# A change to a kernel

A Trainium2 kernel in Tile. Each change is traced through the code before it is run; then its result is given, and at the end why.

## The inputs

From the reference program:

~~~python
D_MODEL = 1024
BATCH = 1
SEQ = 512
DEPTH = 2
N_A_LAYERS = DEPTH // 2
N_B_LAYERS = DEPTH - N_A_LAYERS
D_FF = 2816
EPS = 1e-6
NEG = -1e30
M_HEADS = 8
M_DV = D_MODEL // M_HEADS
M_DQK = M_DV // 2
M_CHUNK = 64
N_QH = 16
N_KVH = 4
HEAD_DIM = 64
CMP_BLOCK = 32
CMP_STRIDE = 16
CMP_HIDDEN = 256
SEL_BLOCK = 64
SEL_TOPK = 16
WINDOW = 512
Q_BLOCK = 64
FORCE_SCORE = 1e4
kernel_name = "yoco_mlstm_nsa_macaron"
_drawn_inputs = setup_inputs
def setup_inputs(seed: int = 0) -> dict:
    key = jax.random.key(seed)
    k = jax.random.split(key, 20)
    f32 = jnp.float32
    def w(kk, shape, fan_in):
        return jax.random.normal(kk, shape, f32) * fan_in ** -0.5
    def gain(kk, shape):
        return 1.0 + 0.02 * jax.random.normal(kk, shape, f32)
    a_in = 2 * M_HEADS * M_DQK + M_HEADS * M_DV + 2 * M_HEADS + D_MODEL
    b_in = N_QH * HEAD_DIM + 3 * N_QH
    nb = jax.random.normal(k[6], (N_A_LAYERS, 2, M_HEADS), f32)
    return {
        "x": jax.random.normal(k[0], (BATCH, SEQ, D_MODEL), f32),
        "ffn_norm": gain(k[1], (DEPTH, 2, D_MODEL)),
        "ffn_w_in": w(k[2], (DEPTH, 2, D_MODEL, 2 * D_FF), D_MODEL),
        "ffn_w_out": w(k[3], (DEPTH, 2, D_FF, D_MODEL), D_FF),
        "mix_norm": gain(k[4], (DEPTH, D_MODEL)),
        "a_w_in": w(k[5], (N_A_LAYERS, D_MODEL, a_in), D_MODEL),
        "a_b_if": jnp.stack([-1.0 + 0.1 * nb[:, 0], 3.0 + 0.5 * nb[:, 1]], axis=1),
        "a_g_head": gain(k[7], (N_A_LAYERS, M_HEADS, M_DV)),
        "a_w_out": w(k[8], (N_A_LAYERS, M_HEADS * M_DV, D_MODEL), M_HEADS * M_DV),
        "kv_norm": gain(k[9], (D_MODEL,)),
        "kv_w": w(k[10], (D_MODEL, 6 * N_KVH * HEAD_DIM), D_MODEL),
        "cmp_pe": 0.02 * jax.random.normal(k[11], (2, CMP_BLOCK, HEAD_DIM), f32),
        "cmp_w1": w(k[12], (2, CMP_BLOCK * HEAD_DIM, CMP_HIDDEN), CMP_BLOCK * HEAD_DIM),
        "cmp_w2": w(k[13], (2, CMP_HIDDEN, HEAD_DIM), CMP_HIDDEN),
        "k_norm": gain(k[14], (3, HEAD_DIM)),
        "b_w_in": w(k[15], (N_B_LAYERS, D_MODEL, b_in), D_MODEL),
        "b_q_norm": gain(k[16], (N_B_LAYERS, HEAD_DIM)),
        "b_w_out": w(k[17], (N_B_LAYERS, N_QH * HEAD_DIM, D_MODEL), N_QH * HEAD_DIM),
    }
def setup_inputs(seed=0):
    import zlib
    import numpy as np
    out = dict(_drawn_inputs(seed))
    spreads = {}
    factors = {'ffn_norm': 3.202,
     'a_g_head': 5.597,
     'kv_norm': 8.0,
     'cmp_pe': 8.0,
     'k_norm': 8.0,
     'b_q_norm': 8.0}
    for name, (base, spread) in spreads.items():
        noise = np.random.default_rng([zlib.crc32(name.encode()), seed]).standard_normal(out[name].shape)
        drawn = base * np.exp(spread * noise) if base else spread * noise
        out[name] = __import__('jax').numpy.asarray(drawn.astype(out[name].dtype))
    for name, factor in factors.items():
        out[name] = (out[name] * factor).astype(out[name].dtype)
    return out
~~~

## The kernel

This version passes the check below. Parts that the changes do not touch are left out, as marked.

~~~python
from collections import deque
from contextlib import ExitStack
import numpy as np
import concourse.bass as bass
import concourse.tile as tile
from concourse import mybir
F32 = mybir.dt.float32
F32R = mybir.dt.float32r
BF16 = mybir.dt.bfloat16
I32 = mybir.dt.int32
AF = mybir.ActivationFunctionType
ALU = mybir.AluOpType
AX = mybir.AxisListType
PSUM = bass.MemoryType.PSUM
P = 128
T = 512
D = 1024
KB = D // P
FF = 2816
FB = FF // P
BIG = 7
THIRDS = ((0, 8), (8, 15), (15, 22))
ORDER = (0, 2, 4, 6, 1, 3, 5, 7)
WINO = (0, 1, 3)
RAW1, RAW2, SUM1, SUM2 = range(4)
H = 8
EPS = 1e-6
NEG = -1e30
NTB = T // P
QH, KVH, HD = 16, 4, 64
CW = 32
NCMP = 31
BANK = ((0, 0), (1, 0), (2, 0), (1, 384))
SEG = tuple(512 * b + c for b, c in BANK)
G_FFN, G_MIX, G_KV, G_HEAD, G_K, G_Q, G_PE, G_BIF, G_N = 0, 32, 48, 56, 64, 67, 68, 100, 102
C_ID, C_CAUS, C_CAUST, C_CMP, C_BD, C_BD2, C_MASKG, C_SEL, C_N = 0, 128, 256, 384, 512, 640, 642, 644, 652
def run(gen):
    for _ in gen:
        pass
def weave(main, fill, ratio):
    due = 0.0
    for _ in main:
        due += ratio
        while due >= 1.0:
            due -= 1.0
            next(fill, None)
class Steps:
    def __init__(self, gen):
        self.gen, self.may, self.due = gen, next(gen), 0.0
    def step(self):
        if self.may is None or not self.may():
            return False
        self.may = next(self.gen, None)
        return True
    def steps(self, ratio):
        self.due = min(self.due + ratio, 3.0)
        while self.due >= 1.0 and self.step():
            self.due -= 1.0
class Dry:
    def __call__(self, *a, **k):
        return self
    __getattr__ = __getitem__ = __enter__ = __call__
    def __exit__(self, *a):
        return False
class Net:
    def __init__(self, ctx, tc, a, order=None):
        self.tc, self.nc, self.a, self.ctx = tc, tc.nc, a, ctx
        pool = lambda name, **k: ctx.enter_context(tc.tile_pool(name=name, **k))
        self.const = pool("const", bufs=1)
        self.hp = pool("h", bufs=1)
        self.wp = pool("w", bufs=3)
        self.sp = pool("stat", bufs=1)
        self.order = None if order is None else deque(order)
        self.asked = []
        self.ready = deque()
        self.units = {}
        self.fp = None
    def stage_x(self, ctx, tc):
        self.xp = ctx.enter_context(tc.tile_pool(name="x", bufs=8, reuse_waits="tile"))
    def load_weight(self):
        nc = self.nc
        name, idx = self.order.popleft()
        if name == "ffn_w":
            self.ready.append(((name, idx), self.load_forms(*idx)))
            return
        ap = self.a[name][idx] if idx else self.a[name]
        o = 1
        if len(ap.shape) == 4:
            p, o, n, m = ap.shape
        else:
            p, n, m = ap.shape
        w = o * n * m
        raw = self.wp.tile([P, 1024], F32, name="wraw", tag="wraw", bufs=2)
        if o == 1:
            nc.sync.dma_start(raw[:p, :w].rearrange("p (n m) -> p n m", m=m), ap)
        else:
            nc.sync.dma_start(raw[:p, :w].rearrange("p (o n m) -> p o n m", o=o, m=m), ap)
        hi = self.wp.tile([P, 1024], F32R, name="whi", tag="whi")
        lo = self.wp.tile([P, 1024], F32R, name="wlo", tag="wlo")
        for c in (slice(0, w // 2), slice(w // 2, w)) if name[0] in "mkc" else (slice(0, w),):
            nc.scalar.activation(hi[:p, c], raw[:p, c], AF.Copy)
            nc.vector.tensor_tensor(lo[:p, c], raw[:p, c], hi[:p, c].bitcast(F32), op=ALU.subtract)
        v = lambda t: t[:p, :w].rearrange("p (n m) -> p n m", m=m)
        self.ready.append(((name, idx), (v(hi), v(lo))))
    def fetch(self, i, p):
        nc, fp = self.nc, self.fp
        a, b = self.a["ffn_in"][i, p], self.a["ffn_in"][i, FB + p]
        raw = fp.tile([P, 2, 4, P], F32, name="uraw", tag="uraw", bufs=2)
        last = fp.tile([P, 4, P], F32, name="ulast", tag="ulast", bufs=2)
        S = fp.tile([P, 4, 4, P], F32, name="usum", tag="usum", bufs=2)
        nc.sync.dma_start(raw.rearrange("p c n m -> p (c n) m"), a)
        nc.sync.dma_start(S[:, 0], b[:, :4])
        nc.sync.dma_start(last, b[:, 4:])
        self.units[i, p] = raw, last, S, b
    def load_forms(self, i, p, group):
        nc, fp = self.nc, self.fp
        if (i, p) not in self.units:
            self.fetch(i, p)
        raw, last, S, b = self.units[i, p]
        fl = lambda t: t.rearrange("p c n m -> p (c n m)")
        if group == RAW1:
            src = fl(raw)
            nc.scalar.activation(S[:, 2], raw[:, 0], AF.Copy, scale=-1.0)
            nc.gpsimd.dma_start(S[:, 0], b[:, 4:], accum_op=ALU.add)
            nc.gpsimd.dma_start(S[:, 2], b[:, :4], accum_op=ALU.add)
        elif group == RAW2:
            src = last.rearrange("p n m -> p (n m)")
        elif group == SUM1:
            nc.vector.tensor_tensor(S[:, 1], S[:, 0], raw[:, 0], op=ALU.subtract)
            src = fl(S[:, :2])
        else:
            nc.vector.tensor_tensor(S[:, 3], raw[:, 1], S[:, 1], op=ALU.subtract)
            src = fl(S[:, 2:])
        w = src.shape[1]
        if group == RAW2:
            hi, lo = (fp.tile([P, w], F32R, name=f"u{n}", tag=f"u{n}", bufs=2) for n in ("hi", "lo"))
        else:
            hi, lo = (self.wp.tile([P, 1024], F32R, name=f"w{n}", tag=f"w{n}") for n in ("hi", "lo"))
        self.split(src, hi, lo)
        if group == RAW1 and p + 1 < FB:
            self.fetch(i, p + 1)
        v = lambda t: t.rearrange("p (c n m) -> p c n m", n=4, m=P)
        return v(hi), v(lo)
    def weight(self, name, *idx, ahead=2):
        self.asked.append((name, idx))
        if self.order is None:
            return self.nc, self.nc
        while self.order and len(self.ready) < 1 + ahead and (self.order[0][0] != "ffn_w" or self.fp is not None):
            self.load_weight()
        key, w = self.ready.popleft()
        assert key == (name, idx)
        return w
    def strip(self, w, k):
        return w[0][:, k, :], w[1][:, k, :]
    def mm(self, out, lhsT, rhs, start, stop):
        self.nc.tensor.matmul(out, lhsT, rhs, start=start, stop=stop)
    def mm3(self, out, l, r, start, stop):
        self.mm(out, l[0], r[0], start, False)
        self.mm(out, l[0], r[1], False, False)
        self.mm(out, l[1], r[0], False, stop)
    def split(self, src, hi, lo):
        self.nc.scalar.activation(hi, src, AF.Copy)
        self.nc.vector.tensor_tensor(lo, src, hi.bitcast(F32), op=ALU.subtract)
    def setup(self):
        nc, a, c = self.nc, self.a, self.const
        self.h = [self.hp.tile([P, T], F32, name=f"h{b}") for b in range(KB)]
        self.g = c.tile([P, G_N], F32, name="gains")
        nc.sync.dma_start(self.g, a["gains"])
        self.cst = c.tile([P, C_N], F32, name="cst")
# ... lines 170 to 173 left out
        self.ones = c.tile([P, 1], F32, name="ones")
        nc.vector.memset(self.ones, 1.0)
        nc.scalar.activation(c.tile([P, 1], F32, name="warm"), self.ones[:, :1], AF.Copy)
    def norm_in(self, gcol, ssq=True, loaded=False, forms=None):
        nc = self.nc
        x, acc = [], []
        if ssq:
            acc = [self.sp.tile([P, T], F32, name=f"ssq{i}", tag=f"ssq{i}") for i in range(2)]
        def parts(b):
            hi = self.xp.tile([P, T], F32R, name="xhi", tag="xhi")
            lo = self.xp.tile([P, T], F32R, name="xlo", tag="xlo")
            g = self.g[:, gcol + b:gcol + b + 1]
            nc.scalar.activation(hi, self.h[b], AF.Copy, scale=g)
            nc.vector.scalar_tensor_tensor(lo, self.h[b], g, hi.bitcast(F32), op0=ALU.mult, op1=ALU.subtract)
            x.append((hi, lo))
        held = {}
        def pair_forms(b):
            t = held[b] = forms.tile([P, T], F32, name="xg", tag="xg", bufs=2)
            nc.scalar.activation(t, self.h[b], AF.Copy, scale=self.g[:, gcol + b:gcol + b + 1])
            if b % 2 == 0:
                return
            one, two, n = held[b - 1], t, T // 2
            F, G = (forms.tile([P, T], F32, name=f"f{c}", tag=f"f{c}", bufs=2) for c in "tu")
            hi = forms.tile([P, 7, n], F32R, name="fhi", tag="fhi", bufs=4)
            lo = forms.tile([P, 7, n], F32R, name="flo", tag="flo", bufs=4)
            sub = lambda o, l, r: nc.vector.tensor_tensor(o, l, r, op=ALU.subtract)
            fl = lambda t: t.rearrange("p f n -> p (f n)")
            self.split(one[:, :n], hi[:, 0], lo[:, 0])
            self.split(two, fl(hi[:, 1:3]), fl(lo[:, 1:3]))
            sub(F[:, :n], one[:, n:], one[:, :n])
            sub(F[:, n:], two[:, n:], F[:, :n])
            self.split(F, fl(hi[:, 3:5]), fl(lo[:, 3:5]))
            sub(G[:, :n], one[:, n:], two[:, n:])
            sub(G[:, n:], two[:, :n], F[:, n:])
            self.split(G, fl(hi[:, 5:]), fl(lo[:, 5:]))
            x.append((hi, lo))
        if forms is not None:
            parts = pair_forms
        def squares(b):
            t = acc[b // 4]
            if b % 4 == 0:
                nc.scalar.activation(t, self.h[b], AF.Square)
            else:
                sq = self.sp.tile([P, T], F32, name="sq", tag="sq", bufs=2)
                nc.scalar.activation(sq, self.h[b], AF.Square)
                (nc.gpsimd if b < 4 else nc.vector).tensor_tensor(t, t, sq, op=ALU.add)
        for b in range(KB):
            parts(b)
            if ssq and not loaded:
                squares(b)
        if ssq and loaded:
            for b in range(KB):
                squares(b)
        if ssq:
            nc.vector.tensor_tensor(acc[1], acc[1], acc[0], op=ALU.add)
        return x, acc[-1] if acc else None
    def rsqrt(self, pool, out, v, tag):
        nc = self.nc
        TS, STT = nc.vector.tensor_scalar, nc.vector.scalar_tensor_tensor
        t = pool.tile([P, out.shape[1]], F32, name="rq", tag=tag, bufs=2)
        y, ti = out.bitcast(I32), t.bitcast(I32)
        TS(ti, v.bitcast(I32), 1, None, op0=ALU.logical_shift_right)
        TS(y, ti, -1.0, float(0x5F3759DF), op0=ALU.mult, op1=ALU.add)
        for _ in range(3):
            nc.vector.tensor_tensor(t, out, out, op=ALU.mult)
            STT(t, t, -0.5, v, op0=ALU.mult, op1=ALU.mult)
            STT(out, t, 1.5, out, op0=ALU.add, op1=ALU.mult)
    def rstd_columns(self, acc, cp):
        for tb in range(NTB):
            self.mm(cp[:, tb:tb + 1], acc[:, tb * P:(tb + 1) * P], self.ones[:, :1], True, True)
        v = self.sp.tile([P, NTB], F32, name="rv", tag="rv")
        self.nc.vector.tensor_scalar(v, cp[:, :NTB], 1.0 / D, EPS, op0=ALU.mult, op1=ALU.add)
        rc = self.sp.tile([P, NTB], F32, name="rc", tag="rc")
        self.rsqrt(self.sp, rc, v, "rt")
        return rc, v
    def rstd_rows(self, rc, ps):
        for tb in range(NTB):
            self.mm(ps[:, tb * P:(tb + 1) * P], rc[:, tb:tb + 1].to_broadcast([P, P]), self.ident, True, True)
        r = self.sp.tile([P, T], F32, name="r", tag="r")
        self.nc.scalar.copy(r, ps)
        return r
    def head_scale(self, pool, cv, sq, var, n):
        nc = self.nc
        for tb in range(NTB):
            self.mm(cv[:, tb, :], sq[:, tb * P:(tb + 1) * P], self.cst[:, C_BD2:C_BD2 + 2], True, True)
        cs = pool.tile([P, NTB, 2], F32, name="cs", tag="cs", bufs=2)
        nc.vector.scalar_tensor_tensor(cs, var[:, :, None].to_broadcast([P, NTB, 2]), n * EPS, cv, op0=ALU.mult, op1=ALU.add)
        c = pool.tile([P, NTB, 2], F32, name="c", tag="c", bufs=KB)
        fl = lambda t: t.rearrange("p t h -> p (t h)")
        self.rsqrt(pool, fl(c), fl(cs), "cq")
        return c
    def ffn(self, i, r=None):
        nc, tc = self.nc, self.tc
        wino = i in WINO
        TT = nc.vector.tensor_tensor
        N = T // 2
        with ExitStack() as ctx:
            pp = ctx.enter_context(tc.tile_pool(name=f"fps{i}", bufs=8 if wino else 6, space=PSUM, reuse_waits="tile"))
            gp = ctx.enter_context(tc.tile_pool(name=f"fg{i}", bufs=8, reuse_waits="tile"))
            if wino:
                self.fp = gp
            else:
                self.stage_x(ctx, tc)
            x, ssq = self.norm_in(G_FFN + i * KB, r is None, i == 0, gp if wino else None)
            ps_mm = lambda: pp.tile([P, T], F32, name="pmm", tag="mm")
            def keep(t):
                hi = gp.tile([P, T], F32R, name="ghi", tag="ghi")
                lo = gp.tile([P, T], F32R, name="glo", tag="glo")
                self.split(t, hi, lo)
                gs.append((hi, lo))
            def gate(pa, pb):
                t = gp.tile([P, T], F32, name="ft", tag="ft", bufs=2)
                u = gp.tile([P, T], F32, name="fu", tag="fu", bufs=2)
                TT(t, pa, r, op=ALU.mult)
                nc.scalar.activation(t, t, AF.Silu)
                TT(u, pb, r, op=ALU.mult)
                TT(t, t, u, op=ALU.mult)
                keep(t)
            def unit(p):
                half = lambda n: gp.tile([P, N], F32, name=n, tag=n, bufs=2)
                def product(ps, w, c, f):
                    for k in range(4):
                        l = w[0][:, c, k, :], w[1][:, c, k, :]
                        self.mm3(ps, l, (x[k][0][:, f, :], x[k][1][:, f, :]), k == 0, k == 3)
                        yield
                def add(o, l, r, eng=nc.vector):
                    eng.tensor_tensor(o, l, r, op=ALU.add)
                P1, P2, P6, P7, P5, P3, P4 = [c for b in (ps_mm() for _ in range(4)) for c in (b[:, :N], b[:, N:])][:7]
                t = gp.tile([P, T], F32, name="ft", tag="ft", bufs=2)
                u = gp.tile([P, T], F32, name="fu", tag="fu", bufs=2)
                p1, p5, u2, u3 = (half(n) for n in ("p1", "p5", "u2", "u3"))
                w = self.weight("ffn_w", i, p, RAW1)
                yield from product(P1, w, 0, 0)
                nc.scalar.copy(p1, P1)
                yield from product(P2, w, 1, 1)
                add(t[:, :N], p1, P2)
                w = self.weight("ffn_w", i, p, RAW2)
                yield from product(P4, w, 0, 6)
                w = self.weight("ffn_w", i, p, SUM1)
                yield from product(P6, w, 1, 4)
                add(u2, p1, P6)
                yield from product(P5, w, 0, 3)
                nc.scalar.copy(p5, P5)
                w = self.weight("ffn_w", i, p, SUM2)
                yield from product(P7, w, 0, 5)
                add(u3, u2, P7)
                add(u[:, :N], u3, P4)
                add(u2, u2, p5, nc.gpsimd)
                add(u[:, N:], u3, p5, nc.gpsimd)
                yield from product(P3, w, 1, 2)
                add(t[:, N:], u2, P3)
                late.append((t, u))
            def gate_unit(t, u):
                TT(t, t, r, op=ALU.mult)
                nc.gpsimd.tensor_tensor(u, u, r, op=ALU.mult)
                nc.scalar.activation(t, t, AF.Silu)
                TT(t, t, u, op=ALU.mult)
                keep(t)
            def pair(p):
                w2 = self.weight("ffn_in", i, p), self.weight("ffn_in", i, FB + p)
                ps = ps_mm(), ps_mm()
                order = [(k, j) for j in range(2) for k in range(KB)]
                if p == 0:
                    order.sort()
                for k, j in order:
                    self.mm3(ps[j], self.strip(w2[j], k), x[ORDER[k]], k == 0, k == KB - 1)
                    yield
                late.append(ps)
            for k0, k1 in THIRDS:
                gs, late = [], []
                for p in range(k0, k1):
                    for n, _ in enumerate(unit(p) if wino else pair(p)):
                        if p == 1 and n == KB and r is None:
                            r = self.rstd_rows(rc, ps_mm())
                        yield
                    if p == 0 and r is None:
                        rc, _ = self.rstd_columns(ssq, ps_mm())
                    if p > 0:
                        while late:
                            (gate_unit if wino else gate)(*late.pop(0))
                n = k1 - k0
                for m in range(0, KB, 2):
                    w2 = [self.weight("ffn_out", i, m + j, slice(None), slice(k0, k1)) for j in range(2)]
                    po = [ps_mm() for _ in range(2)]
                    order = [(k, j) for j in range(2) for k in range(n)]
                    if m == 0:
                        order.sort()
                    for k, j in order:
                        self.mm3(po[j], self.strip(w2[j], k), gs[k], k == 0, k == n - 1)
                        yield
                    for j in range(2):
                        h = self.h[m + j]
                        nc.vector.scalar_tensor_tensor(h, po[j], 0.5, h, op0=ALU.mult, op1=ALU.add)
            self.fp = None
    def mlstm(self):
        nc, tc = self.nc, self.tc
        TT, STT, TS = nc.vector.tensor_tensor, nc.vector.scalar_tensor_tensor, nc.vector.tensor_scalar
        with ExitStack() as ctx:
            pp = ctx.enter_context(tc.tile_pool(name="mps", bufs=1, space=PSUM, reuse_waits="tile"))
            mp = ctx.enter_context(tc.tile_pool(name="ms", bufs=1, reuse_waits="tile"))
            ps_mm = lambda: pp.tile([P, T], F32, name="pmm", tag="mm", bufs=2)
            ps_nm = lambda: pp.tile([P, T], F32, name="pnm", tag="nm", bufs=1)
            row = lambda n, tag, bufs=1: mp.tile([H, T], F32, name=n, tag=tag, bufs=bufs)
            self.stage_x(ctx, tc)
            x, ssq = self.norm_in(G_MIX)
            sel = mp.tile([40, H, P], F32R, name="sel")
            nc.gpsimd.tensor_copy(sel, self.cst[:40, C_SEL:C_SEL + H][:, :, None].to_broadcast([40, H, P]))
            hot = mp.tile([P, 80], F32, name="hot")
            nc.gpsimd.memset(hot, 0.0)
            nc.gpsimd.memset(hot[:, 39:40], 1.0)
            def pair(name, src):
                t = mp.tile([40, T], F32R, name=name, tag="rows", bufs=2)
                nc.gpsimd.memset(t.bitcast(F32), 0.0)
                nc.scalar.activation(t[:H], src, AF.Copy)
                TT(t[32:], src, t[:H].bitcast(F32), op=ALU.subtract)
                return t
            w = self.weight("m_gate")
            pg = ps_mm()
            for k in range(KB):
                self.mm3(pg[:40], self.strip(w, k), x[k], k == 0, k == KB - 1)
            qk, v, sig, num, dm, y = {}, {}, {}, {}, {}, {}
            rc, _ = self.rstd_columns(ssq, ps_nm())
            def gates():
                bif = self.g[:H, G_BIF:G_BIF + 2]
# ... lines 398 to 415 left out
                um = mp.tile([40, T], F32, name="um", tag="tmp", bufs=3)
# ... lines 417 to 426 left out
                uc = mp.tile([P, NTB, H], F32, name="uc")
                nc.scalar.copy(uc, up[:, :, :H])
                e2 = mp.tile([P, NTB, H], F32, name="e2")
                nc.scalar.activation(e2, up[:, :, 32:], AF.Exp, scale=-2.0)
                return nM, uc, e2
            def project_qk(half):
                for j in range(2):
                    for kind in range(2):
# ... lines 435 to 439 left out
                        s = mp.tile([P, T], F32, name="qks", tag="tmp", bufs=3)
# ... lines 441 to 444 left out
                        hi = mp.tile([P, T], F32R, name="qkh", tag="qk", bufs=8)
                        lo = mp.tile([P, T], F32R, name="qkl", tag="qk", bufs=8)
                        self.split(s, hi, lo)
                        qk[kind, 2 * half + j] = (hi, lo)
            def project_v(half):
                ps = [pp.tile([P, T], F32, name="vps", tag="S", bufs=3) for _ in range(3)] + [ps_mm()]
# ... lines 451 to 458 left out
                for tb in range(NTB):
                    hi = mp.tile([P, T], F32R, name="vh", tag="v", bufs=8)
                    lo = mp.tile([P, T], F32R, name="vl", tag="v", bufs=8)
# ... lines 462 to 464 left out
            def project_og():
                for m in range(KB):
                    w = self.weight("m_og", m)
                    ps = ps_mm()
                    for k in range(KB):
                        self.mm3(ps, self.strip(w, k), x[k], k == 0, k == KB - 1)
                        yield
                    s = mp.tile([P, T], F32, name="sig", tag="sig", bufs=8)
                    TT(s, ps, r, op=ALU.mult)
                    sig[m] = s
            def decay(h):
                nm = ps_nm()
                self.mm(nm, sel[:, h, :], nM, True, True)
                E = mp.tile([P, 1280], F32, name="E", tag="big", bufs=BIG)
                dg = mp.tile([P, NTB, P], F32, name="dg", tag="tmp", bufs=3)
# ... lines 480 to 487 left out
            def heads(half):
                first = 4 * half
                E = decay(first)
                d = dm[half] = pp.tile([40, T], F32, name="dm", tag="dm", bufs=1)
                for h in range(first, first + 4):
# ... lines 493 to 495 left out
                    S = [pp.tile([P, T], F32, name="S", tag="S", bufs=3) for _ in range(3)]
# ... lines 497 to 502 left out
                    hi = mp.tile([P, 1280], F32R, name="Wh", tag="big", bufs=BIG)
                    lo = mp.tile([P, 1280], F32R, name="Wl", tag="big", bufs=BIG)
# ... lines 505 to 511 left out
                    pn = pp.tile([P, T], F32, name="pn", tag="pn", bufs=1)
# ... lines 513 to 519 left out
                    n = mp.tile([P, T], F32, name="num", tag="num", bufs=5)
                    nc.scalar.copy(n, pn)
                    sq = mp.tile([P, T], F32, name="sqn", tag="tmp", bufs=3)
# ... lines 523 to 527 left out
                    E = nE
                    yield
            def finish(half):
                d = dm[half]
                s = mp.tile([40, T], F32, name="ds", tag="tmp", bufs=3)
# ... lines 533 to 536 left out
                dc = mp.tile([P, NTB, H], F32, name="dc", tag="dc", bufs=2)
                cf = mp.tile([P, NTB, H], F32, name="cf", tag="cf", bufs=2)
# ... lines 539 to 549 left out
                for h in range(4 * half, 4 * half + 4):
# ... lines 551 to 555 left out
                    hi = self.xp.tile([P, T], F32R, name="yhi", tag="xhi")
                    lo = self.xp.tile([P, T], F32R, name="ylo", tag="xlo")
                    self.split(n, hi, lo)
                    y[h] = (hi, lo)
                    yield
            def project_out(half):
                for m2 in range(4):
                    w = self.weight("m_out", half, m2)
                    for j in range(2):
                        ps = ps_mm()
                        for k in range(4):
                            self.mm3(ps, self.strip(w, 4 * j + k), y[4 * half + k], k == 0, k == 3)
                            yield
                        hh = self.h[2 * m2 + j]
                        TT(hh, ps, hh, op=ALU.add)
# ... lines 571 to 588 left out
    def kv(self):
        nc, tc = self.nc, self.tc
        TT, STT, TS = nc.vector.tensor_tensor, nc.vector.scalar_tensor_tensor, nc.vector.tensor_scalar
        self.kept = ExitStack()
        kvp = self.kept.enter_context(tc.tile_pool(name="kv", bufs=1, reuse_waits="tile"))
        self.K = [kvp.tile([P, 2, T], F32R, name=f"K{h}") for h in range(KVH)]
        self.V = [kvp.tile([P, 2 * KVH, 2 * HD], F32R, name=f"V{tb}") for tb in range(NTB)]
        self.KC = kvp.tile([P, KVH, CW], F32R, name="KC")
        self.VC = kvp.tile([P, KVH, 2, 2 * HD], F32R, name="VC")
        late = ExitStack()
        lp = late.enter_context(tc.tile_pool(name="cs", bufs=1, side="right", reuse_waits="tile"))
        lpp = late.enter_context(tc.tile_pool(name="cps", bufs=1, side="right", space=PSUM, reuse_waits="tile"))
        aux = lambda shape: lpp.tile(shape, F32, name="paux", tag="aux", bufs=2)
        A = [lp.tile([P, KVH, T], F32, name=f"A{kind}") for kind in range(2)]
        with ExitStack() as ctx:
            pp = ctx.enter_context(tc.tile_pool(name="kps", bufs=1, space=PSUM, reuse_waits="tile"))
            mp = ctx.enter_context(tc.tile_pool(name="ks", bufs=1, reuse_waits="tile"))
            ps_mm = lambda: pp.tile([P, T], F32, name="pmm", tag="mm", bufs=6)
            self.stage_x(ctx, tc)
            x, ssq = self.norm_in(G_KV)
            def take(b, ps):
# ... lines 610 to 616 left out
                sq = mp.tile([P, T], F32, name="ksq", tag="ksq", bufs=2)
                nc.scalar.activation(sq, ps, AF.Square)
                f = self.head_scale(mp, aux([P, NTB, 2]), sq, var, HD)
                fb = mp.tile([P, NTB, 2, HD], F32, name="kfb", tag="ksq", bufs=2)
# ... lines 621 to 625 left out
                kn = mp.tile([P, T], F32, name="kn", tag="kn", bufs=2)
                nc.scalar.copy(kn, fp)
                STT(kn, ps, self.g[:, G_K + 1 + br:G_K + 2 + br], kn, op0=ALU.mult, op1=ALU.mult)
                for j in range(2):
                    K = self.K[2 * (b % 2) + j]
# ... lines 631 to 656 left out
            for tb in range(NTB):
                pv = ps4[tb].rearrange("p (h d) -> p h d", d=HD)
                V = self.V[tb]
                nc.scalar.activation(V[:, :, :HD], pv, AF.Copy, scale=rc[:, tb:tb + 1])
                STT(V[:, :, HD:], pv, rc[:, tb:tb + 1], V[:, :, :HD].bitcast(F32), op0=ALU.mult, op1=ALU.subtract)
        def compress():
            n = KVH * NCMP
            for kind in range(2):
                av = A[kind].rearrange("p h (c s) -> p s h c", s=16)
                hp = aux([P, 256])
                for half in range(2):
                    F = lp.tile([P, 8, KVH, NCMP], F32, name="F", tag="F", bufs=1)
# ... lines 669 to 671 left out
                    Fh = lp.tile([P, 8, n], F32R, name="Fh", tag="Fh", bufs=1)
                    Fl = lp.tile([P, 8, n], F32R, name="Fl", tag="Fl", bufs=1)
# ... lines 674 to 681 left out
                hid = lp.tile([P, 256], F32, name="hid", tag="hid")
# ... lines 683 to 688 left out
                ht = lp.tile([P, 2, KVH, rep, CW], F32, name="ht", tag="F")
# ... lines 690 to 693 left out
                hh = lp.tile([P, 2, KVH, rep * CW], F32R, name="hh", tag="Fh")
                hl = lp.tile([P, 2, KVH, rep * CW], F32R, name="hl", tag="Fl")
                self.split(ht.rearrange("p k h g c -> p k h (g c)"), hh, hl)
                yield
                if kind == 0:
# ... lines 699 to 703 left out
                    sq, f, kn = (lp.tile([P, P], F32, name=nm, tag=nm) for nm in ("csq", "cf", "ckn"))
# ... lines 705 to 711 left out
                    kh = lp.tile([P, P], F32R, name="ckh", tag="ckh")
                    nc.scalar.activation(kh, kn, AF.Copy)
                    KC = self.KC.rearrange("p h c -> p (h c)")
# ... lines 715 to 717 left out
                else:
# ... lines 719 to 724 left out
                    vm = lp.tile([64, KVH, 2, HD], F32, name="vm", tag="F")
                    TT(vm, vp[:, :, None, :].to_broadcast([64, KVH, 2, HD]),
                       self.cst[:64, C_MASKG:C_MASKG + 2][:, None, :, None].to_broadcast([64, KVH, 2, HD]), op=ALU.mult)
                    for i in range(2):
                        V = self.VC[64 * i:64 * i + 64]
# ... lines 730 to 734 left out
    def nsa(self):
        nc, tc = self.nc, self.tc
        TT, STT, TS = nc.vector.tensor_tensor, nc.vector.scalar_tensor_tensor, nc.vector.tensor_scalar
        with ExitStack() as ctx:
            pp = ctx.enter_context(tc.tile_pool(name="nps", bufs=1, space=PSUM, reuse_waits="tile"))
            mp = ctx.enter_context(tc.tile_pool(name="ns", bufs=1, reuse_waits="tile"))
            ps_mm = lambda: pp.tile([P, T], F32, name="pmm", tag="S", bufs=5)
            ps_t = lambda: pp.tile([P, T], F32, name="pt", tag="pt", bufs=2)
            ps_s = lambda: pp.tile([P, T], F32, name="S", tag="S", bufs=5)
            self.stage_x(ctx, tc)
            x, ssq = self.norm_in(G_MIX + KB)
            identb = mp.tile([P, P], BF16, name="identb")
            nc.gpsimd.tensor_copy(identb, self.ident)
            causb = mp.tile([P, 2, P], BF16, name="causb")
            nc.gpsimd.tensor_copy(causb, self.cst[:, C_CAUS:C_CAUS + P][:, None, :].to_broadcast([P, 2, P]))
            cmpb = mp.tile([P, NTB, 2, CW], BF16, name="cmpb")
# ... lines 751 to 754 left out
            def project_q(b):
# ... lines 756 to 760 left out
                sq = self.sp.tile([P, T], F32, name="qsq", tag="sq", bufs=2)
                nc.scalar.activation(sq, ps, AF.Square)
                qs = self.sp.tile([P, T], F32, name="qs", tag=f"ssq{b % 2}")
                nc.scalar.activation(qs, ps, AF.Copy, scale=gq)
                for j in range(2):
                    s, e = slice(64 * j, 64 * j + 64), slice(64 - 64 * j, 128 - 64 * j)
                    hi = mp.tile([P, T], F32R, name="qh", tag="q", bufs=8)
                    lo = mp.tile([P, T], F32R, name="ql", tag="q", bufs=8)
# ... lines 769 to 775 left out
                cn[b] = mp.tile([P, NTB, 2], F32, name="cn", tag="cn", bufs=KB)
                TS(cn[b], c[b], -1.0, None, op0=ALU.mult)
                yield
            def gates():
# ... lines 780 to 785 left out
                sg = self.sp.tile([P, T], F32, name="sg", tag="sq", bufs=2)
# ... lines 787 to 793 left out
            def compressed(b):
# ... lines 795 to 804 left out
                st = lambda n: mp.tile([P, NTB, 2], F32, name=n, tag=n, bufs=2)
# ... lines 806 to 809 left out
                p = mp.tile([P, NTB, 2, CW], F32, name="cp", tag="cp", bufs=2)
# ... lines 811 to 822 left out
                t = cw[b] = mp.tile([P, T], F32R, name="ct", tag="ct", bufs=1)
                self.split(pt[:64], t[:64], t[64:])
            ROW = (0, 128, 384, 768)
            def head(h):
# ... lines 827 to 829 left out
                def weights(tb, brs):
                    n, m = (tb + 1) * P, len(brs)
                    for br in brs:
                        if pr[br] is None:
                            pr[br] = mp.tile([P, 1280], F32, name="pr", tag="pr", bufs=4)
                    ts, bs = slice(tb * P, n), slice(brs[0], brs[-1] + 1)
                    S = ps_s().rearrange("p (b n) -> p b n", b=m)
# ... lines 837 to 839 left out
                    small = lambda name: mp.tile([P, 2], F32, name=name, tag=name, bufs=8)
# ... lines 841 to 852 left out
                def front():
                    for tb, brs in ((3, (0,)), (3, (1,)), (2, (0,)), (2, (1,)), (1, (0, 1)), (0, (0, 1))):
                        yield lambda: h // 2 < qdone[0] and all(read[br] >= h - 1 for br in brs)
                        weights(tb, brs)
                def back():
                    po = pp.tile([P, T], F32, name="po", tag="o", bufs=1)
# ... lines 859 to 861 left out
                    started[0] += 1
                    def apply(group, at, hi, lo):
                        for (br, sb), c0 in zip(group, at):
                            n = T - sb * P
                            for part in (hi, lo):
                                self.mm(po[:, sb * P:], self.V[sb][:, br * KVH + g, :], part[:, c0:c0 + n], False,
                                        group is groups[-1] and part is lo)
                    for group in groups:
# ... lines 870 to 876 left out
                        hi = mp.tile([P, T], F32R, name="pth", tag="pth", bufs=3)
                        lo = mp.tile([P, T], F32R, name="ptl", tag="ptl", bufs=3)
# ... lines 879 to 888 left out
                    if j == 0:
                        o[b] = mp.tile([P, T], F32, name="o", tag="o", bufs=8)
                    t = self.sp.tile([HD, T], F32, name="ot", tag="sq", bufs=2)
# ... lines 892 to 895 left out
            def project_out(half):
                for k in range(4 * half, 4 * half + 4):
                    hi = self.xp.tile([P, T], F32R, name="ohi", tag="xhi")
                    lo = self.xp.tile([P, T], F32R, name="olo", tag="xlo")
# ... lines 900 to 910 left out
            def fills():
                for b in range(2, KB):
                    q = project_q(b)
                    for _ in range(KB):
                        next(q)
                        yield lambda: True
                    yield lambda: fronted[0] >= 2 * b - 2
                    run(q)
                    qdone[0] = b + 1
                for _ in out0:
                    yield lambda: True
            def all_fronts():
                for h in range(QH):
                    if h % 2 == 0:
                        yield from compressed(h // 2)
                    f, backs[h] = head(h)
                    yield from f
                    fronted[0] = h + 1
# ... lines 929 to 934 left out
            gate = mp.tile([P, NTB, 3 * QH], F32, name="gate")
# ... lines 936 to 953 left out
    def store(self):
        for b in range(KB):
            (self.nc.sync if b % 2 else self.nc.scalar).dma_start(self.a["out"][b * P:(b + 1) * P, :], self.h[b])
STAGES = ("ffn0", "mlstm", "ffn1", "kv", "ffn2", "nsa", "ffn3")
def trace(tc, a, order, stages):
    with ExitStack() as ctx:
        net = Net(ctx, tc, a, order)
# ... lines 961 to 976 left out
def body(tc, a, stages=STAGES):
    trace(tc, a, trace(Dry(), Dry(), None, stages), stages)
def blocks(w):
    k, m = w.shape
    return np.ascontiguousarray(w.reshape(k // P, P, m // P, P).transpose(2, 1, 0, 3))
def columns(w):
    k, m = w.shape
    return np.ascontiguousarray(w.reshape(k // P, P, m).transpose(1, 0, 2))
def halves(w):
    w = w.reshape(2, 4, P, 4, 2, P).transpose(0, 3, 2, 4, 1, 5)
    return np.ascontiguousarray(w).reshape(2, 4, P, KB, P)
# ... lines 988 to 999 left out
    for part in range(2):
        c[32 * part:32 * part + H, C_SEL:C_SEL + H] = np.eye(H)
    return c
def layout(inputs):
# ... lines 1004 to 1011 left out
    for j in range(3):
        g[:, G_K + j] = np.tile(f["k_norm"][j], 2)
    g[:, G_Q] = np.tile(f["b_q_norm"][0], 2)
# ... lines 1015 to 1024 left out
    gate = np.zeros((D, 40), np.float32)
# ... lines 1026 to 1042 left out
def kernel(**inputs):
    import concourse.bacc as bacc
    from concourse.bass_utils import run_bass_kernel_spmd
    nc = bacc.Bacc("TRN2", target_bir_lowering=False, num_devices=1)
    arrays = layout(inputs)
    a = {n: nc.dram_tensor(f"in_{n}", v.shape, F32, kind="ExternalInput").ap() for n, v in arrays.items()}
    a["out"] = nc.dram_tensor("out_0_dram", (D, T), F32, kind="ExternalOutput").ap()
    with tile.TileContext(nc) as tc:
        body(tc, a)
    r = run_bass_kernel_spmd(nc, [{f"in_{n}": v for n, v in arrays.items()}], core_ids=[0])
    return np.ascontiguousarray(r.results[0]["out_0_dram"].T)[None]
~~~

## The check

Each version is built for the chip and then run in the instruction-level simulator with its race detector on. The run must end, and the outputs must be finite and agree with the reference within bounds. A version can fail by a data race, a semaphore race, a deadlock, NaN or inf, wrong values, a read of memory that it has not written, or a refusal by the build. The simulator fills memory that was never written with NaN and refuses most reads of bytes that still belong to an earlier tile. Tile gives a tile its slot at its first write; tiles of one tag take their slots in the order in which the code first writes them, while other ready work may be reordered; a deadlock over slots is found when the kernel is built.

## Change 1, to the kernel above

~~~diff
--- before.py
+++ after.py
@@ -22,7 +22,7 @@
 THIRDS = ((0, 8), (8, 15), (15, 22))
 ORDER = (0, 2, 4, 6, 1, 3, 5, 7)
 WINO = (0, 1, 3)
-RAW1, RAW2, SUM1, SUM2 = range(4)
+RAW1, SUM1, SUM2, RAW2 = range(4)
 H = 8
 EPS = 1e-6
 NEG = -1e30
@@ -112,41 +112,50 @@
         nc.sync.dma_start(S[:, 0], b[:, :4])
         nc.sync.dma_start(last, b[:, 4:])
         self.units[i, p] = raw, last, S, b
+    def add_up(self, i, p):
+        nc = self.nc
+        raw, last, S, b = self.units[i, p]
+        nc.scalar.activation(S[:, 2], raw[:, 0], AF.Copy, scale=-1.0)
+        nc.gpsimd.dma_start(S[:, 0], b[:, 4:], accum_op=ALU.add)
+        nc.gpsimd.dma_start(S[:, 2], b[:, :4], accum_op=ALU.add)
     def load_forms(self, i, p, group):
         nc, fp = self.nc, self.fp
         if (i, p) not in self.units:
             self.fetch(i, p)
+            self.add_up(i, p)
         raw, last, S, b = self.units[i, p]
         fl = lambda t: t.rearrange("p c n m -> p (c n m)")
         if group == RAW1:
             src = fl(raw)
-            nc.scalar.activation(S[:, 2], raw[:, 0], AF.Copy, scale=-1.0)
-            nc.gpsimd.dma_start(S[:, 0], b[:, 4:], accum_op=ALU.add)
-            nc.gpsimd.dma_start(S[:, 2], b[:, :4], accum_op=ALU.add)
-        elif group == RAW2:
-            src = last.rearrange("p n m -> p (n m)")
         elif group == SUM1:
             nc.vector.tensor_tensor(S[:, 1], S[:, 0], raw[:, 0], op=ALU.subtract)
             src = fl(S[:, :2])
-        else:
+        elif group == SUM2:
             nc.vector.tensor_tensor(S[:, 3], raw[:, 1], S[:, 1], op=ALU.subtract)
             src = fl(S[:, 2:])
+        else:
+            src = last.rearrange("p n m -> p (n m)")
         w = src.shape[1]
         if group == RAW2:
             hi, lo = (fp.tile([P, w], F32R, name=f"u{n}", tag=f"u{n}", bufs=2) for n in ("hi", "lo"))
         else:
             hi, lo = (self.wp.tile([P, 1024], F32R, name=f"w{n}", tag=f"w{n}") for n in ("hi", "lo"))
         self.split(src, hi, lo)
-        if group == RAW1 and p + 1 < FB:
-            self.fetch(i, p + 1)
+        if p + 1 < FB:
+            if group == RAW1:
+                self.fetch(i, p + 1)
+            elif group == SUM2:
+                self.add_up(i, p + 1)
         v = lambda t: t.rearrange("p (c n m) -> p c n m", n=4, m=P)
         return v(hi), v(lo)
+    def load_ahead(self, n):
+        while self.order and len(self.ready) < n and (self.order[0][0] != "ffn_w" or self.fp is not None):
+            self.load_weight()
     def weight(self, name, *idx, ahead=2):
         self.asked.append((name, idx))
         if self.order is None:
             return self.nc, self.nc
-        while self.order and len(self.ready) < 1 + ahead and (self.order[0][0] != "ffn_w" or self.fp is not None):
-            self.load_weight()
+        self.load_ahead(1 + ahead)
         key, w = self.ready.popleft()
         assert key == (name, idx)
         return w
@@ -186,29 +195,27 @@
             nc.scalar.activation(hi, self.h[b], AF.Copy, scale=g)
             nc.vector.scalar_tensor_tensor(lo, self.h[b], g, hi.bitcast(F32), op0=ALU.mult, op1=ALU.subtract)
             x.append((hi, lo))
-        held = {}
-        def pair_forms(b):
-            t = held[b] = forms.tile([P, T], F32, name="xg", tag="xg", bufs=2)
-            nc.scalar.activation(t, self.h[b], AF.Copy, scale=self.g[:, gcol + b:gcol + b + 1])
-            if b % 2 == 0:
-                return
-            one, two, n = held[b - 1], t, T // 2
-            F, G = (forms.tile([P, T], F32, name=f"f{c}", tag=f"f{c}", bufs=2) for c in "tu")
+        def pair_forms(j):
+            n = T // 2
+            c1, c2 = slice(n, T), slice(0, n)
             hi = forms.tile([P, 7, n], F32R, name="fhi", tag="fhi", bufs=4)
             lo = forms.tile([P, 7, n], F32R, name="flo", tag="flo", bufs=4)
+            one, two = (forms.tile([P, T], F32, name="xg", tag="xg", bufs=2) for _ in range(2))
+            F, G = (forms.tile([P, T], F32, name="ff", tag="fu", bufs=2) for _ in range(2))
             sub = lambda o, l, r: nc.vector.tensor_tensor(o, l, r, op=ALU.subtract)
             fl = lambda t: t.rearrange("p f n -> p (f n)")
-            self.split(one[:, :n], hi[:, 0], lo[:, 0])
-            self.split(two, fl(hi[:, 1:3]), fl(lo[:, 1:3]))
-            sub(F[:, :n], one[:, n:], one[:, :n])
-            sub(F[:, n:], two[:, n:], F[:, :n])
+            x.append((hi, lo))
+            for t, b in (one, 2 * j), (two, 2 * j + 1):
+                nc.scalar.activation(t, self.h[b], AF.Copy, scale=self.g[:, gcol + b:gcol + b + 1])
+            self.split(one[:, c1], hi[:, 0], lo[:, 0])
+            self.split(two[:, c1], hi[:, 1], lo[:, 1])
+            sub(F[:, :n], one[:, c2], one[:, c1])
+            sub(F[:, n:], two[:, c2], F[:, :n])
             self.split(F, fl(hi[:, 3:5]), fl(lo[:, 3:5]))
-            sub(G[:, :n], one[:, n:], two[:, n:])
-            sub(G[:, n:], two[:, :n], F[:, n:])
+            sub(G[:, :n], one[:, c2], two[:, c2])
+            sub(G[:, n:], two[:, c1], F[:, n:])
             self.split(G, fl(hi[:, 5:]), fl(lo[:, 5:]))
-            x.append((hi, lo))
-        if forms is not None:
-            parts = pair_forms
+            self.split(two[:, c2], hi[:, 2], lo[:, 2])
         def squares(b):
             t = acc[b // 4]
             if b % 4 == 0:
@@ -218,7 +225,12 @@
                 nc.scalar.activation(sq, self.h[b], AF.Square)
                 (nc.gpsimd if b < 4 else nc.vector).tensor_tensor(t, t, sq, op=ALU.add)
         for b in range(KB):
-            parts(b)
+            if forms is None:
+                parts(b)
+            elif b % 2:
+                pair_forms(b // 2)
+                if b == 5:
+                    self.load_ahead(2)
             if ssq and not loaded:
                 squares(b)
         if ssq and loaded:
@@ -268,70 +280,60 @@
         TT = nc.vector.tensor_tensor
         N = T // 2
         with ExitStack() as ctx:
-            pp = ctx.enter_context(tc.tile_pool(name=f"fps{i}", bufs=8 if wino else 6, space=PSUM, reuse_waits="tile"))
+            pp = ctx.enter_context(tc.tile_pool(name=f"fps{i}", bufs=4 if wino else 3, space=PSUM, reuse_waits="tile"))
             gp = ctx.enter_context(tc.tile_pool(name=f"fg{i}", bufs=8, reuse_waits="tile"))
             if wino:
                 self.fp = gp
             else:
                 self.stage_x(ctx, tc)
             x, ssq = self.norm_in(G_FFN + i * KB, r is None, i == 0, gp if wino else None)
-            ps_mm = lambda: pp.tile([P, T], F32, name="pmm", tag="mm")
-            def keep(t):
+            ps_mm = lambda: pp.tile([P, 2 * T], F32, name="pmm", tag="mm")
+            def gate(pa, pb):
+                t = pa if wino else gp.tile([P, T], F32, name="ft", tag="ft", bufs=2)
                 hi = gp.tile([P, T], F32R, name="ghi", tag="ghi")
                 lo = gp.tile([P, T], F32R, name="glo", tag="glo")
+                TT(t, pa, r, op=ALU.mult)
+                nc.scalar.activation(t, t, AF.Silu)
+                TT(t, t, pb, op=ALU.mult)
                 self.split(t, hi, lo)
                 gs.append((hi, lo))
-            def gate(pa, pb):
-                t = gp.tile([P, T], F32, name="ft", tag="ft", bufs=2)
-                u = gp.tile([P, T], F32, name="fu", tag="fu", bufs=2)
-                TT(t, pa, r, op=ALU.mult)
-                nc.scalar.activation(t, t, AF.Silu)
-                TT(u, pb, r, op=ALU.mult)
-                TT(t, t, u, op=ALU.mult)
-                keep(t)
             def unit(p):
-                half = lambda n: gp.tile([P, N], F32, name=n, tag=n, bufs=2)
                 def product(ps, w, c, f):
                     for k in range(4):
                         l = w[0][:, c, k, :], w[1][:, c, k, :]
                         self.mm3(ps, l, (x[k][0][:, f, :], x[k][1][:, f, :]), k == 0, k == 3)
                         yield
-                def add(o, l, r, eng=nc.vector):
-                    eng.tensor_tensor(o, l, r, op=ALU.add)
-                P1, P2, P6, P7, P5, P3, P4 = [c for b in (ps_mm() for _ in range(4)) for c in (b[:, :N], b[:, N:])][:7]
-                t = gp.tile([P, T], F32, name="ft", tag="ft", bufs=2)
+                def add(o, one, two):
+                    v = lambda t: t.rearrange("p (c n) -> p c n", n=N)
+                    TT(v(o), one[:, None, :].to_broadcast([P, 2, N]), v(two), op=ALU.add)
+                X, Y = ps_mm(), ps_mm()
+                P2, P6, P1, _ = (X[:, c * N:(c + 1) * N] for c in range(4))
+                P7, P5, P4, P3 = (Y[:, c * N:(c + 1) * N] for c in range(4))
+                p1 = gp.tile([P, N], F32, name="p1", tag="p1", bufs=2)
+                t = gp.tile([P, 3 * N], F32, name="ft", tag="ft", bufs=2)
+                v = gp.tile([P, 2 * N], F32, name="fv", tag="fv", bufs=2)
                 u = gp.tile([P, T], F32, name="fu", tag="fu", bufs=2)
-                p1, p5, u2, u3 = (half(n) for n in ("p1", "p5", "u2", "u3"))
                 w = self.weight("ffn_w", i, p, RAW1)
                 yield from product(P1, w, 0, 0)
                 nc.scalar.copy(p1, P1)
                 yield from product(P2, w, 1, 1)
-                add(t[:, :N], p1, P2)
+                w = self.weight("ffn_w", i, p, SUM1)
+                yield from product(P5, w, 0, 3)
+                yield from product(P6, w, 1, 4)
+                add(t[:, N:], p1, X[:, :2 * N])
+                w = self.weight("ffn_w", i, p, SUM2)
+                yield from product(P7, w, 0, 5)
+                add(v, t[:, 2 * N:], Y[:, :2 * N])
+                yield from product(P3, w, 1, 2)
+                TT(t[:, :N], v[:, N:], P3, op=ALU.add)
                 w = self.weight("ffn_w", i, p, RAW2)
                 yield from product(P4, w, 0, 6)
-                w = self.weight("ffn_w", i, p, SUM1)
-                yield from product(P6, w, 1, 4)
-                add(u2, p1, P6)
-                yield from product(P5, w, 0, 3)
-                nc.scalar.copy(p5, P5)
-                w = self.weight("ffn_w", i, p, SUM2)
-                yield from product(P7, w, 0, 5)
-                add(u3, u2, P7)
-                add(u[:, :N], u3, P4)
-                add(u2, u2, p5, nc.gpsimd)
-                add(u[:, N:], u3, p5, nc.gpsimd)
-                yield from product(P3, w, 1, 2)
-                add(t[:, N:], u2, P3)
-                late.append((t, u))
-            def gate_unit(t, u):
-                TT(t, t, r, op=ALU.mult)
-                nc.gpsimd.tensor_tensor(u, u, r, op=ALU.mult)
-                nc.scalar.activation(t, t, AF.Silu)
-                TT(t, t, u, op=ALU.mult)
-                keep(t)
+                add(u, v[:, :N], Y[:, N:3 * N])
+                late.append((t[:, :T], u))
             def pair(p):
                 w2 = self.weight("ffn_in", i, p), self.weight("ffn_in", i, FB + p)
-                ps = ps_mm(), ps_mm()
+                ps = ps_mm()
+                ps = ps[:, :T], ps[:, T:]
                 order = [(k, j) for j in range(2) for k in range(KB)]
                 if p == 0:
                     order.sort()
@@ -344,26 +346,28 @@
                 for p in range(k0, k1):
                     for n, _ in enumerate(unit(p) if wino else pair(p)):
                         if p == 1 and n == KB and r is None:
-                            r = self.rstd_rows(rc, ps_mm())
+                            r = self.rstd_rows(rc, ps_mm()[:, :T])
                         yield
                     if p == 0 and r is None:
                         rc, _ = self.rstd_columns(ssq, ps_mm())
                     if p > 0:
                         while late:
-                            (gate_unit if wino else gate)(*late.pop(0))
+                            gate(*late.pop(0))
                 n = k1 - k0
                 for m in range(0, KB, 2):
                     w2 = [self.weight("ffn_out", i, m + j, slice(None), slice(k0, k1)) for j in range(2)]
-                    po = [ps_mm() for _ in range(2)]
+                    po = ps_mm()
                     order = [(k, j) for j in range(2) for k in range(n)]
                     if m == 0:
                         order.sort()
                     for k, j in order:
-                        self.mm3(po[j], self.strip(w2[j], k), gs[k], k == 0, k == n - 1)
+                        self.mm3(po[:, j * T:(j + 1) * T], self.strip(w2[j], k), gs[k], k == 0, k == n - 1)
                         yield
                     for j in range(2):
                         h = self.h[m + j]
-                        nc.vector.scalar_tensor_tensor(h, po[j], 0.5, h, op0=ALU.mult, op1=ALU.add)
+                        o = gp.tile([P, T], F32, name="fo", tag="fu", bufs=2)
+                        nc.vector.scalar_tensor_tensor(o, po[:, j * T:(j + 1) * T], 0.5, r, op0=ALU.mult, op1=ALU.mult)
+                        TT(h, h, o, op=ALU.add)
             self.fp = None
     def mlstm(self):
         nc, tc = self.nc, self.tc
~~~

### Trace

**Step 1. Hunks in order.**
- Group numbering: RAW1, SUM1, SUM2, RAW2 become 0, 1, 2, 3.
- `add_up` takes over the negated copy and the two accumulating DMAs into `S`. It runs with the first fetch, then at SUM2 for unit p+1.
- `load_ahead(n)` is split out of `weight`.
- `pair_forms(j)` handles a pair at once, swaps the token halves (`c1` is the second half), and puts F and G in tag `fu`. `load_ahead(2)` is called at b == 5.
- PSUM tiles become [P, 1024] F32 (two banks), with 4 or 3 bufs instead of 8 or 6.
- `gate` no longer scales the up branch by `r`; `gate_unit` goes.
- `unit` has a new product order, a `ft` of 768 columns and a new `fv`; p5, u2 and u3 go.
- `pair` and the output loop use halves of one tile. The output goes through `o` (tag `fu`), scaled by 0.5 and `r`.

**Step 2. Does moving `add_up` lose or double an addition?**
For p=0, RAW1 finds no unit, so it calls `fetch(i, 0)` and `add_up(i, 0)`, then `fetch(i, 1)`. SUM2 of 0 runs `add_up(i, 1)`. RAW1 of 1 finds the unit, adds nothing, and fetches 2. SUM2 of 20 adds unit 21, and `p + 1 < FB` stops both actions at 21. Each unit gets one addition. `S[:, 0]` is written by the sync DMA, then accumulated; `S[:, 2]` is written by the activation, then accumulated. The Trainium skill (DMA: Bandwidth & Descriptors) warns that nothing holds the bytes of an accumulate against another access and asks for a wait on the earlier completion. Both accesses are to one tile's bytes, so the tracked dependency supplies that wait, and SUM1's read of `S[:, 0]` likewise comes after it.

**Step 3. Slots of the unit buffers.**
At RAW1 of p, the fetch of p+1 needs the slots of p-1 (bufs=2). The last readers of `raw` and `S` of p-1 are in SUM2 of p-1, and that of `last` is in RAW2 of p-1. Both are earlier in the order that the dry trace records, since `unit` now asks RAW1, SUM1, SUM2, RAW2. No cycle there.

**Step 4. Does `load_ahead(2)` misbehave?**
On the dry pass `self.order` is None, so the loop ends. On the real pass `self.fp = gp` is set before `norm_in`, so RAW1 and SUM1 of unit 0 can load, using two of three `whi` slots whose earlier users are already issued. SUM1's subtraction on Vector waits for the gpsimd DMA into `S[:, 0]`, which waits for earlier DMAs. Nothing there needs later Vector work. The next `weight(RAW1)` fills to 3 and pops the expected key.

**Step 5. Forms of x.**
B11=`one[c1]`, B21=`two[c1]`, B12=`one[c2]`, B22=`two[c2]`. Forms 0, 1, 2 are B11, B21, B22. F holds T1=B12-B11 and T2=B22-T1; G holds B12-B22=-T3 and B21-T2=-T4. All seven slices are written, slice 2 by the last split. `xg` has two live tiles and two bufs, and every reader of pair j precedes the first write of pair j+1. F and G likewise fill the two `fu` slots.

**Step 6. Does the new combination give the right halves?**
Weights: SUM1 gives S1=A21+A22 and S2=S1-A11; SUM2 gives A21-A11=-S3 and S4=A12-S2. The products are P1=A11·B11, P2=A12·B21, P5=S1·T1, P6=S2·T2, P7=S3·T3, P3=S4·B22, P4=-A22·T4.
X columns are P2 0–255, P6 256–511, P1 512–767. Y columns are P7 0–255, P5 256–511, P4 512–767, P3 768–1023.
`add(t[:, N:], p1, X[:, :2 * N])` gives t[256:512]=P1+P2=C11 and t[512:768]=P1+P6=U2. `add(v, ...)` gives U3=U2+P7 and U4=U2+P5. t[0:256]=U4+P3=C12. `add(u, v[:, :N], Y[:, N:3 * N])` gives U3+P5=C22 and U3+P4=C21. C12 and C22 belong to column group 2, tokens 0–255, and lie first; C11 and C21 lie second. Token order is natural again.

**Step 7. PSUM groups and banks.**
Could a start flag spoil a finished product? P5 is unread when P7 starts in the same bank. The Trainium skill (PSUM) says `first_mm` clears bits over the bank, not data. P5 takes no later accumulation, and the groups run one after another, so P5's data stands. The same holds for P2 under P6. X columns 768–1023 are never written; no line reads them.
P3 is read by Vector while P4 targets the same bank of Y. The read is traced before P4's first matmul, and same-bank accesses by two engines within a tensor are serialized. `Y[:, N:3 * N]` crosses a bank; the skill's Advanced Engine Details allows reading multiple banks in one instruction. Each matmul stays in one bank: 256 columns in `unit`, 512 in `pair` and output.

**Step 8. PSUM slots.**
Wino: 4×4 KiB is all 16 KiB, as 8×2 was. X0, Y0, the column tile C and X1 take four slots; Y1 takes X0's after its adds. At p=1, n=8 the row tile takes a slot freed by Y0 or C. Non-wino: 3×4=12 KiB, six banks as before, beside two for `aux`. If r were None there, pair 0's tile, C and pair 1's tile fill three, and the row tile takes C's after `rv` is read. No hold on a later instruction appears.

**Step 9. SBUF slots and space.**
For p=0 the gate is delayed, so t0, t1 and u0, u1 live together: two bufs each, released by the gates before unit 2. `fo` takes `fu` after those gates. The wino pool per partition loses p5, u2 and u3 (6 KiB) and gains 2 KiB in `ft` and 4 KiB in `fv`; the change is zero.
At the output, loading the fourth weight waits for out0's matmuls, whose `gs` splits and PSUM slot precede it; nothing circular.

**Step 10. Is moving r legal?**
The new result is Σ W·silu(g·r)·u, then times 0.5·r per token. `r` is constant over partitions, since `rstd_rows` broadcasts it, and the projection is linear over features, so it matches. `o` reads one PSUM and one SBUF input; `TT(t, t, pb)` likewise, or two SBUF at partition 0 for wino. r's last read moves to the final output block. Its tag has one slot, and in ffn0, ffn1 and ffn3 the next writer comes in a later stage if at all. For ffn2 the caller and `trace` are partly left out; the old code already read r to the last third.

**Step 11. Broadcast operand.**
`one[:, None, :].to_broadcast([P, 2, N])` matches `v(two)` and `v(o)` as [P, 2, 256]; the input is step 0 in a later dim, with dim 0 still partitions. No shape mismatch.

**Step 12. Weighing.**
No traced place leads to a fault. The riskiest new access is P4 writing the Y bank from which Vector reads P3; the same-tile bank tracking, with `TT(t[:, :N], v[:, N:], P3, op=ALU.add)` placed before P4, closes it. Residual doubt lies in the two-bank tiles and the unprinted caller of ffn2. The forecast is that this version passes.

Verdict before the run: it passes the check (chance of passing: 88 in 100).

### Result

The version passed the check. It also gave the right result on a Trainium2 chip.

## Why change 1 passed

A near version deadlocked:

~~~text
DeadlockException: Deadlock detected!
Tile wraw_1296 (needed by I-1297, InstDMACopy from kernel.py::95) is waiting for a slot of tag 'wraw' (without tag= or offset=, a tile's tag is its name) of pool 'w' (bufs=2); all of that tag's slots are held by wraw_1222, wraw_1257.
Tile ft_503 (needed by I-505, InstTensorTensor from kernel.py::299) is waiting for a slot of tag 'ft' (without tag= or offset=, a tile's tag is its name) of pool 'fg0' (bufs=2); all of that tag's slots are held by ft_235, ft_377.
[cut]
~~~

From that version to this one:

~~~diff
--- before.py
+++ after.py
@@ -289,16 +289,13 @@
             x, ssq = self.norm_in(G_FFN + i * KB, r is None, i == 0, gp if wino else None)
             ps_mm = lambda: pp.tile([P, 2 * T], F32, name="pmm", tag="mm")
-            def part(k):
-                lo = gs[k]
+            def gate(pa, pb):
+                t = pa if wino else gp.tile([P, T], F32, name="ft", tag="ft", bufs=2)
                 hi = gp.tile([P, T], F32R, name="ghi", tag="ghi")
-                self.split(lo.bitcast(F32), hi, lo)
-                gs[k] = hi, lo
-            def gate(pa, pb):
-                t = gp.tile([P, T], F32, name="ft", tag="ft", bufs=2)
-                g = gp.tile([P, T], F32R, name="glo", tag="glo")
+                lo = gp.tile([P, T], F32R, name="glo", tag="glo")
                 TT(t, pa, r, op=ALU.mult)
                 nc.scalar.activation(t, t, AF.Silu)
-                TT(g.bitcast(F32), t, pb, op=ALU.mult)
-                gs.append(g)
+                TT(t, t, pb, op=ALU.mult)
+                self.split(t, hi, lo)
+                gs.append((hi, lo))
             def unit(p):
                 def product(ps, w, c, f):
@@ -351,17 +348,10 @@
                         if p == 1 and n == KB and r is None:
                             r = self.rstd_rows(rc, ps_mm()[:, :T])
-                        if p == k1 - 1 and n % 7 == 6:
-                            part(n // 7)
                         yield
                     if p == 0 and r is None:
                         rc, _ = self.rstd_columns(ssq, ps_mm())
-                    if p == k1 - 1:
-                        for k in range(len(gs)):
-                            if not isinstance(gs[k], tuple):
-                                part(k)
                     if p > 0:
                         while late:
                             gate(*late.pop(0))
-                part(-1)
                 n = k1 - k0
                 for m in range(0, KB, 2):
~~~

The place that could most easily break is the `ft` tag in a Winograd stage. `unit` makes one `ft` tile per unit and puts `t[:, :T]` in `late`, and no gate runs until p=1 ends. So the tiles of units 0 and 1 hold both slots (`bufs=2`) when the first gate starts. This version's `t = pa if wino else gp.tile(...)` lets the gate work in place, so it asks for no third slot. Both tiles are released by their gates before unit 2 writes.

The near version took `t = gp.tile([P, T], F32, name="ft", tag="ft", bufs=2)` in every stage. Its first write is `TT(t, pa, r, op=ALU.mult)`, and `pa` is itself a view of unit 0's `ft`. The message agrees: `ft_503`, needed by the InstTensorTensor I-505 in pool `fg0`, waits while `ft_235` and `ft_377` hold the tag. These are likely the tiles of units 0 and 1. The write needs a slot that is freed only after that same instruction has read its input.

The `wraw_1296` wait is likely downstream.

The rule comes from the message and the stated slot behaviour: a tile takes its slot at first write, from its tag's `bufs`. The `part` lines differ too, but they take only `ghi`, not `ft`.

The trace in hindsight. The outcome was reached, but the deciding line was only half covered. Step 9 counts "two bufs each, released by the gates before unit 2", which is right. It never quotes `t = pa if wino`, the reason why the gate needs no third `ft` slot. Step 12 gives the top risk to P4 beside P3 in one Y bank; the near version's run points at the `ft` slots instead. The recounts hold: 6 KiB lost against 2 + 4 KiB gained, and 4×4 KiB of PSUM. The pass settles the doubt over two-bank tiles and over `r` in ffn2, whose caller is left out (`trace`); step 10 rested there partly on the old code's use. The chip run agrees.

To carry over. When a gate is deferred until two units are live, count the tag's slots at the gate's first write, including any temporary it takes from the tag of its own input; working in place avoids the third slot.
